# A change to a kernel

A Trainium2 kernel in Tile for eight cores. Each change is traced through the code before it is run; then its result is given, and at the end why.

## The inputs

From the reference program:

~~~python
D_MODEL = 1024
BATCH = 1
SEQ = 1024
DEPTH = 1
CHUNK = 64
D_MIX = D_MODEL
RET_WIDTH = D_MIX // 2
RET_HEADS = 4
RET_DK = RET_WIDTH // RET_HEADS
RET_DV = RET_WIDTH // RET_HEADS
ROPE_BASE = 10000.0
GLA_WIDTH = D_MIX - RET_WIDTH
GLA_HEADS = 4
GLA_KEY_WIDTH = GLA_WIDTH // 2
GLA_DK = GLA_KEY_WIDTH // GLA_HEADS
GLA_DV = GLA_WIDTH // GLA_HEADS
GLA_GATE_RANK = 16
GLA_GATE_TAU = 16.0
D_FF = 4 * D_MODEL
LN_EPS = 1e-5
DEEPNORM_ALPHA = (2.0 * DEPTH) ** 0.25
DEEPNORM_BETA = (8.0 * DEPTH) ** -0.25
IN_SPLITS = (RET_WIDTH, RET_WIDTH, RET_WIDTH, RET_WIDTH,
             GLA_KEY_WIDTH, GLA_KEY_WIDTH, GLA_WIDTH, GLA_WIDTH, GLA_GATE_RANK)
D_IN_PROJ = sum(IN_SPLITS)
VALUE_SLOTS = (2, 6)
kernel_name = 'hybrid_retention_gla_deepnorm_adaln'
_first_inputs = setup_float32
_narrow_inputs = setup_float32
~~~

The reference program's inputs, by name, type and shape, before any split over the cores:

~~~text
x: bfloat16 [1, 1024, 1024]
c: bfloat16 [1, 1024]
w_ada: bfloat16 [1, 1024, 6144]
b_ada: bfloat16 [1, 6144]
w_in: bfloat16 [1, 1024, 3600]
ret_norm_w: bfloat16 [1, 512]
gla_gate_w: bfloat16 [1, 16, 256]
gla_gate_b: bfloat16 [1, 256]
gla_norm_w: bfloat16 [1, 512]
w_out: bfloat16 [1, 1024, 1024]
ln1_w: bfloat16 [1, 1024]
ln1_b: bfloat16 [1, 1024]
w_ff1: bfloat16 [1, 1024, 4096]
w_ff2: bfloat16 [1, 4096, 1024]
ln2_w: bfloat16 [1, 1024]
ln2_b: bfloat16 [1, 1024]
~~~

## The kernel

This version passes the check below.

~~~python
import functools
import math
import numpy as np
import ml_dtypes
import concourse.bass as bass
import concourse.tile as tile
from concourse import mybir
from concourse.libnrt import (
    PhysicalAddress,
    get_dma_mask_from_physical,
    logical_to_physical_core_id,
)
BF = mybir.dt.bfloat16
F32 = mybir.dt.float32
U16 = mybir.dt.uint16
ACTF = mybir.ActivationFunctionType
ALU = mybir.AluOpType
POOL = mybir.EngineType.Pool
NCORES = 8
ALPHA = 2.0 ** 0.25
EPS = 1e-5
CLAMP = 85.0 * 16.0
def input_shard_spec():
    tok = ("core_a", "core_b")
    return {
        "x": (None, tok, None),
        "w_ff1": (None, None, "hbm"),
        "w_ff2": (None, None, "hbm"),
        "ret_norm_w": (None, "hbm"),
        "gla_norm_w": (None, "hbm"),
        "gla_gate_w": (None, None, "hbm"),
        "gla_gate_b": (None, "hbm"),
        "ln2_w": (None, "hbm"),
        "ln2_b": (None, "hbm"),
    }
@functools.cache
def _phys(node, logical):
    return logical_to_physical_core_id(logical, node, trn_type="TRN2")
@functools.cache
def _engines(node, base, src, dsts):
    ps = _phys(node, base + src)
    legal = []
    for d in dsts:
        m = get_dma_mask_from_physical(ps, _phys(node, base + d))
        legal.append([e for e in range(16) if m >> e & 1])
    taken = [[] for _ in dsts]
    free = set(range(16))
    far = [i for i in range(len(dsts)) if len(legal[i]) < 16]
    near = [i for i in range(len(dsts)) if len(legal[i]) == 16]
    for group in (far, near):
        pool = [e for e in range(16) if e in free and all(e in legal[i] for i in group)]
        for n, i in enumerate(group):
            k = len(pool) // len(group)
            taken[i] = pool[n * k : n * k + k]
            free -= set(taken[i])
    return tuple(sum(1 << e for e in t) for t in taken)
def _tables():
    f = np.float32
    bf = ml_dtypes.bfloat16
    gam = 1.0 - 2.0 ** (-5.0 - np.arange(4, dtype=np.float64))
    t = np.arange(128, dtype=np.float64)
    inv = 1.0 / (10000.0 ** np.linspace(0.0, 1.0, 64, dtype=np.float32))
    s_, t_ = np.meshgrid(t, t, indexing="ij")
    same = (s_ // 64) == (t_ // 64)
    before = (s_ // 64) < (t_ // 64)
    tab = np.zeros((8, 128, 416), f)
    for r in range(8):
        g, h = r // 2, r % 2
        blocks = (1 - h, h)
        for j in range(2):
            gm = gam[2 * h + j]
            tab[r, :, 0 + j] = gm ** (127 - t)
            for s in range(2):
                tab[r, :, 2 + 2 * s + j] = gm ** (255 - 128 * blocks[s] - t)
                for i in range(3):
                    tab[r, :, 10 + 6 * s + 2 * i + j] = gm ** (256 * i + 128 * blocks[s])
            tab[r, :, 6 + j] = EPS * 128.0 / gm ** (2 * (t + 1))
            tab[r, :, 8 + j] = EPS * 64.0
            lg = math.log(gm)
            e = np.where(same, np.abs(t_ - s_) - t_ - 1, np.where(before, -s_ - 1, 0))
            tab[r, :, 32 + 128 * j : 160 + 128 * j] = np.where(same | before, np.exp(lg * e), 0.0)
        rope = np.zeros((128, 2, 2, 64), bf)
        for s in range(2):
            tab[r, :, 22 + 2 * s] = blocks[s]
            tab[r, :, 23 + 2 * s] = 1 - blocks[s]
            ang = (g * 256 + blocks[s] * 128 + t)[:, None].astype(f) * inv[None, :].astype(f)
            rope[:, s, 0] = np.cos(ang)
            rope[:, s, 1] = np.sin(ang)
        tab[r, :, 288:416] = rope.reshape(128, 256).view(f)
    seg = (s_ // 32) == (t_ // 32)
    lower = seg & (s_ <= t_)
    upper = seg & (s_ > t_)
    m1 = (lower | ((same | before) & ~seg)).astype(np.uint16)
    m2 = upper.astype(np.uint16)
    ident = np.eye(128, dtype=bf).view(np.uint16)
    return tab, np.concatenate([ident, m1, m2], 1)
def kernel(tc, ins, outs):
    nc = tc.nc
    out = outs[0]
    PE, ACT, DVE, GP, SP = nc.tensor, nc.scalar, nc.vector, nc.gpsimd, nc.sync
    tab_np, con_np = _tables()
    tab_d = nc.inline_tensor(tab_np, name="rank_tab")
    con_d = nc.inline_tensor(con_np, name="const_tab")
    pid = nc.sync.partition_id()
    hh = pid % 2
    oh = 1 - hh
    gg = pid // 2
    x, c, w_ada, b_ada, w_in = ins["x"], ins["c"], ins["w_ada"], ins["b_ada"], ins["w_in"]
    w_out, w_ff1, w_ff2 = ins["w_out"], ins["w_ff1"], ins["w_ff2"]
    from contextlib import ExitStack
    with ExitStack() as st:
        cp = st.enter_context(tc.tile_pool(name="const", bufs=1))
        wk = st.enter_context(tc.tile_pool(name="work", bufs=2))
        sm = st.enter_context(tc.tile_pool(name="small", bufs=4))
        pacc = st.enter_context(tc.tile_pool(name="pacc", bufs=4, space=bass.MemoryType.PSUM))
        ptr = st.enter_context(tc.tile_pool(name="ptr", bufs=2, space=bass.MemoryType.PSUM))
        po = st.enter_context(tc.tile_pool(name="po", bufs=1, space=bass.MemoryType.PSUM))
        def T(shape, dt, name):
            return cp.tile(shape, dt, name=name)
        ovl = st.enter_context(tc.tile_pool(name="ovl", bufs=1))
        def V(shape, dt, name, off):
            return ovl.tile(shape, dt, name=name, offset=off * 1024)
        modA = T([128, 8, 2], F32, "modA")
        modB = T([128, 8, 4], F32, "modB")
        urec = T([128, 3, 386], BF, "urec")
        mixR = T([128, 4, 128], BF, "mixR")
        hF = [[T([128, 16, 128], BF, f"hF{b}{i}") for i in range(2)] for b in range(2)]
        u2R = T([128, 8, 128], BF, "u2R")
        x1o = T([128, 2, 512], F32, "x1o")
        stR = [T([128, 12 + 6 * (b > 0)], F32, f"stR{b}") for b in range(3)]
        og = [[T([128, 4, 2, 256], BF, f"og{b}{c}") for c in range(2)] for b in range(2)]
        shared = [modA, modB, urec, mixR, u2R, x1o, *hF[0], *hF[1], *stR, *og[0], *og[1]]
        cc = st.enter_context(
            tc.collective(
                replica_groups=[list(range(8))],
                shared_outs=[t[:] for t in shared],
                sems=17,
            )
        )
        S_MODA, S_MODB, S_ST, S_MIX, S_U2, S_X1, S_H00, S_H01, S_H10, S_H11, S_S0, S_S1, S_S2, S_O00, S_O01, S_O10, S_O11 = cc.sems
        def arms():
            for arm in tc.SwitchCoreId([POOL], n=512):
                rank = arm.logical % 8
                yield arm.node_id_4, arm.logical - rank, rank
        def send(node, base, rank, sem, items):
            masks = _engines(node & 1, base, rank, tuple(d for d, _, _ in items))
            tr = []
            for (d, src, dst), m in zip(items, masks):
                pa = PhysicalAddress.from_phys(_phys(node & 1, base + d))
                tr.append(
                    bass.RemoteDMATransfer(
                        dma_engine_mask=m,
                        srcs=[src],
                        dsts=[bass.Dst(dst, rid=pa.rid, pnc=pa.pnc, write_sem=sem.sem)],
                    )
                )
            cc.remote_dma_fused(tr)
            return [bin(m).count("1") for m in masks]
        def exchange(sem, inc, acquire, plan):
            for node, base, rank in arms():
                send(node, base, rank, sem, plan(rank))
            if inc:
                cc.wait_inc(sem, inc, acquire=acquire)
        E_ = mybir.EngineType
        st.enter_context(tc.manual_schedule(engines={E_.PE, E_.SP, E_.Pool, E_.DVE, E_.Activation}))
        NOP = 64
        ACT.preload_act_table_set("natural_log_exp_and_others")
        c_sb = T([128, 8], BF, "c_sb")
        ACT.dma_start(c_sb[:], c[0, :].rearrange("(p k) -> p k", p=128))
        con = T([128, 384], U16, "con")
        ACT.dma_start(con[:], con_d[:, :])
        x_sb = V([128, 2, 1024], BF, "x_sb", 40)
        for b, off in enumerate((oh, hh)):
            SP.dma_start(x_sb[:, b, :], x[0, bass.ds(off * 128, 128), :])
        warm = T([128, 512], BF, "warm")
        GP.memset(warm[:], 0.0)
        epst = T([128, 1], F32, "epst")
        GP.memset(epst[:], EPS)
        sgl = T([128, 2, 2, 128], BF, "sgl")
        GP.memset(sgl[:], 0.0)
        us = T([128, 386], BF, "us")
        urx = T([128, 3, 256], BF, "urx")
        GP.memset(urx[:], 0.0)
        uf = T([128, 2, 512], BF, "uf")
        GP.memset(uf[:, :, 256:512], 0.0)
        wA = V([128, 8, 256], BF, "wA", 0)
        ada = w_ada[0].rearrange("(p k) n -> p k n", p=128)
        for k in range(0, 8, 4):
            SP.dma_start(wA[:, k : k + 4, :], ada[:, k : k + 4, bass.ds(pid * 256, 256)])
        ident = con[:, 0:128].bitcast(BF)
        gmask = con[:, 128:384].rearrange("p (m t) -> p m t", m=2)
        bA = T([128, 2], BF, "bA")
        SP.dma_start(bA[:], b_ada[0, bass.ds(pid * 256, 256)].rearrange("(t p) -> p t", p=128), allow_slow_non_contiguous=True)
        wi = w_in[0].rearrange("(k p) n -> p k n", p=128)
        def load(dst, src, n, step):
            for k in range(0, n, step):
                SP.dma_start(dst[:, k : k + step], src(k, k + step))
        w_glr = T([128, 240], BF, "w_glr")
        GP.memset(w_glr[:, 128:240], 0.0)
        GP.dma_start(w_glr[:, 0:128].rearrange("p (k n) -> p k n", k=8), wi[:, :, 3584:3600])
        w_gqk = [V([128, 8, 128], BF, f"w_gqk{j}", 4 - 4 * j) for j in range(2)]
        load(w_gqk[0], lambda a, b: wi[:, a:b, bass.ds(hh * 128 + 2048, 128)], 8, 4)
        gate_w = T([16, 128], BF, "gate_w")
        GP.dma_start(gate_w[:], ins["gla_gate_w"][0])
        gate_b = T([128, 1], BF, "gate_b")
        GP.dma_start(gate_b[:], ins["gla_gate_b"][0, :].rearrange("(p o) -> p o", o=1))
        load(w_gqk[1], lambda a, b: wi[:, a:b, bass.ds(hh * 128 + 2304, 128)], 8, 2)
        w_rqk = V([128, 8, 2, 256], BF, "w_rqk", 16)
        w_v = V([128, 8, 2, 256], BF, "w_v", 8)
        w_g = V([128, 8, 2, 256], BF, "w_g", 24)
        for j in range(2):
            load(w_rqk[:, :, j, :], lambda a, b: wi[:, a:b, bass.ds(hh * 256 + 512 * j, 256)], 8, 4)
        tab = T([128, 416], F32, "tab")
        SP.dma_start(tab[:], tab_d[bass.ds(pid, 1)].rearrange("o p n -> p (o n)"))
        rmask = tab[:, 32:288].rearrange("p (j t) -> p j t", j=2)
        rope = tab[:, 288:416].bitcast(BF).rearrange("p (b s c) -> p b s c", b=2, s=2)
        for j in range(2):
            load(w_v[:, :, j, :], lambda a, b: wi[:, a:b, bass.ds(hh * 256 + (1024 + 1536 * j), 256)], 8, 4)
        for j in range(2):
            load(w_g[:, :, j, :], lambda a, b: wi[:, a:b, bass.ds(hh * 256 + (1536 + 1536 * j), 256)], 8, 4)
        wB = V([128, 8, 512], BF, "wB", 32)
        load(wB, lambda a, b: ada[:, a:b, bass.ds(pid * 512 + 2048, 512)], 8, 1)
        bB = T([128, 4], BF, "bB")
        SP.dma_start(bB[:], b_ada[0, bass.ds(pid * 512 + 2048, 512)].rearrange("(t p) -> p t", p=128), allow_slow_non_contiguous=True)
        wn = T([128, 512], BF, "wn")
        for i, nm in enumerate(("ret_norm_w", "gla_norm_w")):
            SP.dma_start(wn[:, 256 * i : 256 * i + 256], ins[nm][0:1, :].broadcast_to([128, 256]))
        SP.nop(cycle_cnt=1400)
        wo = V([128, 8, 1024], BF, "wo", 55)
        wov = w_out[0].rearrange("(a h b p) n -> p a h b n", a=2, h=2, b=2, p=128)
        for ri, rv in ((1, oh), (0, hh)):
            for a in range(2):
                for b in range(2):
                    for ci in range(2):
                        SP.dma_start(
                            wo[:, 4 * ri + 2 * a + b, 512 * ci : 512 * ci + 512],
                            wov[:, a, bass.ds(rv, 1), b, 512 * ci : 512 * ci + 512].rearrange("p o n -> p (o n)"),
                        )
        l1w = T([128, 1024], BF, "l1w")
        l1b = T([128, 1024], BF, "l1b")
        for ci in range(2):
            cs_ = slice(512 * ci, 512 * ci + 512)
            SP.dma_start(l1w[:, cs_], ins["ln1_w"][0:1, cs_].broadcast_to([128, 512]))
            SP.dma_start(l1b[:, cs_], ins["ln1_b"][0:1, cs_].broadcast_to([128, 512]))
        wf1 = T([128, 8, 2048], BF, "wf1")
        f1v = w_ff1[0].rearrange("(k p) n -> p k n", p=128)
        for q in range(4):
            for k in range(8):
                SP.dma_start(wf1[:, k, 512 * q : 512 * q + 512], f1v[:, k, 512 * q : 512 * q + 512])
                SP.nop(cycle_cnt=NOP)
        l2w = T([128, 512], BF, "l2w")
        SP.dma_start(l2w[:], ins["ln2_w"][0:1, :].broadcast_to([128, 512]))
        l2b = T([128, 512], BF, "l2b")
        SP.dma_start(l2b[:], ins["ln2_b"][0:1, :].broadcast_to([128, 512]))
        LO, HI = slice(0, 64), slice(64, 128)
        l2h = V([128, 2, 256], BF, "l2h", 58)
        for i, nm in enumerate(("ln2_w", "ln2_b")):
            for c, pr in enumerate((LO, HI)):
                SP.dma_start(l2h[pr, i, :], ins[nm][0:1, 256 * c : 256 * c + 256].broadcast_to([64, 256]))
        def dummy(n):
            ps = pacc.tile([128, 512], F32, name="acc")
            for _ in range(n):
                PE.matmul(ps[:], lhsT=warm[:, 0:128], rhs=warm[:, 0:512], start=True, stop=True)
        def rsqrt(dst, var, scale=1.0, bias=None):
            l_ = sm.tile(list(dst.shape), F32, name="rs_l")
            ACT.activation(l_[:], var, ACTF.Ln, scale=scale, bias=0.0 if bias is None else bias)
            ACT.activation(dst, l_[:], ACTF.Exp, scale=-0.5)
        dummy(8)
        cs = T([128, 8], BF, "cs")
        ce = sm.tile([128, 8], F32, name="ce")
        DVE.tensor_scalar(ce[:], c_sb[:], -60.0, None, ALU.max)
        ACT.activation(ce[:], ce[:], ACTF.Exp, scale=-1.0)
        ACT.activation(ce[:], ce[:], ACTF.Ln, bias=1.0)
        ACT.activation(ce[:], ce[:], ACTF.Exp, scale=-1.0)
        DVE.tensor_tensor(cs[:], c_sb[:], ce[:], ALU.mult)
        def ada_mm(w, n):
            ps = pacc.tile([128, 512], F32, name="acc")
            for j in range(n):
                for k in range(8):
                    PE.matmul(ps[:, j : j + 1], lhsT=w[:, k, 128 * j : 128 * j + 128], rhs=cs[:, k : k + 1], start=k == 0, stop=k == 7)
            return ps
        xn = V([128, 2, 1024], BF, "xn", 44)
        D1 = 1.0 / 1024.0
        def sq(dst, src):
            jk = wk.tile([128, 1024], BF, name="xh")
            ACT.activation(jk[:, 0 : src.shape[-1]], src, ACTF.Square, scale=1.0 / 32.0, accum_out=dst)
        def rstd(m, q0, q1, nm):
            nv = sm.tile([128, 1], F32, name="nv" + nm)
            DVE.scalar_tensor_tensor(nv[:], m, m, q0, ALU.mult, ALU.subtract)
            rs = sm.tile([128, 1], F32, name="rs" + nm)
            rsqrt(rs[:], nv[:], scale=-1.0, bias=q1)
            return rs
        def norm_x(b, m, rs):
            DVE.tensor_scalar(xn[:, b, :], x_sb[:, b, :], m[:, 0:1], rs[:], ALU.subtract, ALU.mult)
        s6 = sm.tile([128, 12], F32, name="s6")
        for i in range(2):
            DVE.bn_stats(s6[:, 6 * i : 6 * i + 6], x_sb[:, 0, 512 * i : 512 * i + 512])
        mvx = sm.tile([128, 2], F32, name="mv")
        DVE.bn_aggr(mvx[:], s6[:])
        sx1 = sm.tile([128, 2], F32, name="sx1")
        sq(sx1[:, 1:2], x_sb[:, 1, :])
        jk = wk.tile([128, 1024], BF, name="xh")
        DVE.tensor_scalar(jk[:], x_sb[:, 1, :], D1, None, ALU.mult, ALU.add, accum_out=sx1[:, 0:1])
        rsx = sm.tile([128, 1], F32, name="rs")
        rsqrt(rsx[:], mvx[:, 1:2], bias=epst[:])
        mx1 = sx1
        rsx1 = rstd(sx1[:, 0:1], epst[:], sx1[:, 1:2], "x")
        mA = T([128, 2], F32, "mA")
        ps = ada_mm(wA, 2)
        norm_x(0, mvx, rsx)
        DVE.tensor_tensor(mA[:], ps[:, 0:2], bA[:], ALU.add)
        exchange(S_MODA, 16, [modA[:]], lambda r: [(d, mA[:], modA[:, r, :]) for d in range(8)])
        norm_x(1, mx1, rsx1)
        pts = [ptr.tile([128, 4, 256], BF, name="tr") for _ in range(2)]
        for b in range(2):
            for kt in range(8):
                PE.transpose(pts[kt // 4][:, kt % 4, 128 * b : 128 * b + 128], xn[:, b, 128 * kt : 128 * kt + 128], ident)
            if b == 0:
                dummy(1)
        dummy(2)
        sc1 = T([128, 8], F32, "sc1")
        mAf = modA[:].rearrange("p r t -> p (r t)")
        DVE.tensor_scalar(sc1[:], mAf[:, 8:16], 1.0, None, ALU.add)
        uT = V([128, 8, 256], BF, "uT", 48)
        KO = (0, 4, 1, 5, 2, 6, 3, 7)
        for kt in KO:
            if kt < 4:
                DVE.tensor_scalar(uT[:, kt, :], pts[kt // 4][:, kt % 4, :], sc1[:, kt : kt + 1], mAf[:, kt : kt + 1], ALU.mult, ALU.add)
            else:
                ACT.activation(uT[:, kt, :], pts[kt // 4][:, kt % 4, :], ACTF.Identity, bias=mAf[:, kt : kt + 1], scale=sc1[:, kt : kt + 1])
        ps = pacc.tile([128, 512], F32, name="acc")
        gqk_ps = pacc.tile([128, 512], F32, name="acc")
        for k in KO:
            PE.matmul(ps[:, 0:256], lhsT=w_glr[:, 16 * k : 16 * k + 128], rhs=uT[:, k, :], start=k == 0, stop=k == 7)
            PE.matmul(gqk_ps[:, 0:256], lhsT=w_gqk[0][:, k, :], rhs=uT[:, k, :], start=k == 0, stop=k == 7)
        glr = T([16, 256], BF, "glr")
        DVE.tensor_copy(glr[:], ps[0:16, 0:256])
        gbf = T([128, 1], F32, "gbf")
        DVE.tensor_copy(gbf[:], gate_b[:])
        zp = pacc.tile([128, 512], F32, name="acc")
        for k in range(8):
            PE.matmul(gqk_ps[:, 256:512], lhsT=w_gqk[1][:, k, :], rhs=uT[:, k, :], start=k == 0, stop=k == 7)
            if k == 3:
                PE.matmul(zp[:, 0:256], lhsT=gate_w[:], rhs=glr[:], start=True, stop=True)
        zm = T([128, 256], F32, "zm")
        DVE.tensor_scalar(zm[:], zp[:, 0:256], gbf[:], 0.0, ALU.add, ALU.min)
        za = T([128, 256], F32, "za")
        ACT.activation(za[:], zp[:, 0:256], ACTF.Abs, bias=gbf[:])
        ACT.activation(za[:], za[:], ACTF.Exp, scale=-1.0)
        ACT.activation(za[:], za[:], ACTF.Ln, bias=1.0)
        gqk = T([128, 2, 256], BF, "gqk")
        ACT.activation(gqk[:].rearrange("p a b -> p (a b)"), gqk_ps[:], ACTF.Copy)
        gq, gk = gqk[:, 0, :], gqk[:, 1, :]
        bb = T([128, 2, 128], F32, "bb")
        for b in range(2):
            DVE.tensor_tensor_scan(bb[:, b, :], zm[:, 128 * b : 128 * b + 128], za[:, 128 * b : 128 * b + 128], 0.0, ALU.add, ALU.subtract)
        I16 = 1.0 / 16.0
        bend = T([128, 2], F32, "bend")
        DVE.tensor_scalar(bend[:], bb[:, :, 127], I16, None, ALU.mult)
        es = T([128, 2, 128], BF, "es")
        for b in range(2):
            ACT.activation(es[:, b, :], bb[:, b, :], ACTF.Exp, scale=-I16, bias=bend[:, b : b + 1])
        ea = T([128, 5], F32, "ea")
        for i in range(2):
            DVE.tensor_scalar(ea[:, 2 * i : 2 * i + 2], tab[:, 22 + 2 * i : 24 + 2 * i], bend[:, 1 - i : 2 - i], None, ALU.mult)
        DVE.tensor_tensor(ea[:, 4:5], bend[:, 0:1], bend[:, 1:2], ALU.add)
        dec = T([128, 5], F32, "dec")
        ACT.activation(dec[:], ea[:], ACTF.Exp)
        eb = T([128, 256], BF, "eb")
        ACT.activation(eb[:], bb[:].rearrange("p b t -> p (b t)"), ACTF.Exp, scale=I16)
        dd = V([128, 3, 256], F32, "dd", 52)
        b4 = bb[:].rearrange("p b (c s) -> p (b c) s", c=2)
        b8 = bb[:].rearrange("p b (c s) -> p (b c) s", c=4)
        DVE.tensor_tensor(dd[:, 2, :].rearrange("p (b t) -> p b t", b=8), b8, b8[:, :, 15:16].broadcast_to([128, 8, 32]), ALU.subtract)
        DVE.tensor_scalar(dd[:, 2, :], dd[:, 2, :], CLAMP, -CLAMP, ALU.min, ALU.max)
        DVE.tensor_tensor(dd[:, 0, :].rearrange("p (b t) -> p b t", b=2), bb[:], bb[:, :, 63:64].broadcast_to([128, 2, 128]), ALU.subtract)
        DVE.tensor_tensor(dd[:, 1, :].rearrange("p (b t) -> p b t", b=4), b4, b4[:, :, 31:32].broadcast_to([128, 4, 64]), ALU.subtract)
        ks = T([128, 4, 128], BF, "ks")
        DVE.tensor_tensor(ks[:, 0:2, :], gk.rearrange("p (b t) -> p b t", b=2), es[:], ALU.mult)
        for i in range(2):
            DVE.tensor_scalar(ks[:, 2 + i, :], ks[:, i, :], dec[:, 2 * i + 1 : 2 * i + 2], None, ALU.mult)
        DVE.tensor_copy(us[:, 384:386], dec[:, 4:5].broadcast_to([128, 2]))
        rqs = V([128, 2, 512], BF, "rqs", 44)
        qk = V([128, 2, 512], BF, "qk", 4)
        kd = V([128, 2, 2, 2, 128], BF, "kd", 6)
        el = T([128, 2, 256], BF, "el")
        ep = T([128, 256], BF, "ep")
        em = T([128, 256], BF, "em")
        for b in range(2):
            ps = pacc.tile([128, 512], F32, name="acc")
            for j in range(2):
                for k in range(8):
                    PE.matmul(ps[:, 256 * j : 256 * j + 256], lhsT=uT[:, k, 128 * b : 128 * b + 128], rhs=w_rqk[:, k, j, :], start=k == 0, stop=k == 7)
            ACT.activation(rqs[:, b, :], ps[:], ACTF.Copy)
            if b == 0:
                ACT.activation(ep[:], dd[:, 2, :], ACTF.Exp, scale=I16)
                ACT.activation(em[:], dd[:, 2, :], ACTF.Exp, scale=-I16)
            else:
                ACT.activation(dd[:, 0:2, :], dd[:, 0:2, :], ACTF.Abs)
                ACT.activation(el[:], dd[:, 0:2, :], ACTF.Exp, scale=-I16)
            X = rqs[:, b, :].rearrange("p (j s c) -> p j s c", j=4, s=2)
            cosb = rope[:, b, 0, :].unsqueeze(1).broadcast_to([128, 8, 64])
            sinb = rope[:, b, 1, :].unsqueeze(1).broadcast_to([128, 4, 64])
            ra = wk.tile([128, 512], BF, name="ra")
            DVE.tensor_tensor(ra[:].rearrange("p (j c) -> p j c", j=8), rqs[:, b, :].rearrange("p (j c) -> p j c", j=8), cosb, ALU.mult)
            rb = wk.tile([128, 4, 2, 64], BF, name="rb")
            DVE.tensor_tensor(rb[:, :, 0, :], X[:, :, 1, :], sinb, ALU.mult)
            DVE.tensor_tensor(rb[:, :, 1, :], X[:, :, 0, :], sinb, ALU.mult)
            q4 = qk[:, b, :].rearrange("p (j s c) -> p j s c", j=4, s=2)
            a4 = ra[:].rearrange("p (j s c) -> p j s c", j=4, s=2)
            DVE.tensor_tensor(q4[:, :, 0, :], a4[:, :, 0, :], rb[:, :, 0, :], ALU.subtract)
            DVE.tensor_tensor(q4[:, :, 1, :], a4[:, :, 1, :], rb[:, :, 1, :], ALU.add)
            for j in range(2):
                kj = qk[:, b, 256 + 128 * j : 384 + 128 * j]
                DVE.tensor_scalar(kd[:, b, 1, j, :], kj, tab[:, 2 + 2 * b + j : 3 + 2 * b + j], None, ALU.mult)
        v = T([128, 2, 512], BF, "v")
        kst = T([128, 4, 128], BF, "kst")
        qkT = V([128, 2, 4, 128], BF, "qkT", 22)
        def prod(t_, a, e):
            DVE.tensor_tensor(t_, a, e, ALU.mult)
        def prod_tile(name):
            return T([128, 256], BF, name)
        gl = V([128, 8, 256], BF, "gl", 0)
        qp, km, qm, kp, q1, k1, q2, k2 = (gl[:, i, :] for i in range(8))
        qx = [prod_tile(f"qx{i}") for i in range(3)]
        qi = prod_tile("qi")
        GP.tensor_tensor(qi[:], gq, eb[:], ALU.mult)
        for i in range(2):
            GP.tensor_scalar(qx[0][:, 128 * i : 128 * i + 128], qi[:, 128 * i : 128 * i + 128], dec[:, 2 * i : 2 * i + 1], None, ALU.mult)
        GP.tensor_tensor(q2, gq, el[:, 1, :], ALU.mult)
        GP.tensor_tensor(k2, gk, el[:, 1, :], ALU.mult)
        GP.tensor_tensor(q1, gq, el[:, 0, :], ALU.mult)
        GP.tensor_tensor(k1, gk, el[:, 0, :], ALU.mult)
        def kd_own(b):
            for j in range(2):
                GP.tensor_scalar(kd[:, b, 0, j, :], qk[:, b, 256 + 128 * j : 384 + 128 * j], tab[:, j : j + 1], None, ALU.mult)
        def v_mm(b):
            ps = pacc.tile([128, 512], F32, name="acc")
            for j in range(2):
                for k in range(8):
                    PE.matmul(ps[:, 256 * j : 256 * j + 256], lhsT=uT[:, k, 128 * b : 128 * b + 128], rhs=w_v[:, k, j, :], start=k == 0, stop=k == 7)
            return ps
        def v_evac(b, ps):
            s2 = sm.tile([128, 2], F32, name="vsum")
            for j in range(2):
                ACT.activation(v[:, b, 128 * j : 128 * j + 128], ps[:, 128 * j : 128 * j + 128], ACTF.Copy, accum_out=s2[:, j : j + 1])
            ACT.activation(v[:, b, 256:512], ps[:, 256:512], ACTF.Copy)
            DVE.tensor_scalar(s2[:], s2[:], 1.0 / 128.0, None, ALU.mult)
            for j in range(2):
                o_ = v[:, b, 128 * j : 128 * j + 128]
                DVE.tensor_scalar(o_, o_, s2[:, j : j + 1], None, ALU.subtract)
        def qk_tr(b):
            pt = ptr.tile([128, 4, 256], BF, name="tr")
            for j in range(4):
                PE.transpose(pt[:, j, 0:128], qk[:, b, 128 * j : 128 * j + 128], ident)
            return pt
        def qk_evac(b, pt):
            ACT.activation(qkT[:, b], pt[:, :, 0:128], ACTF.Copy)
        def gla_scores():
            ps = [po.tile([128, 512], F32, name=f"o{j}") for j in range(2)]
            pr = [slice(0, 64), slice(64, 128)]
            jobs = []
            for b in range(2):
                bs = slice(128 * b, 128 * b + 128)
                jobs.append((slice(0, 128), bs, km, bs, qp, bs))
                jobs.append((slice(0, 128), slice(256 + 128 * b, 384 + 128 * b), kp, bs, qm, bs))
            for b in range(2):
                o = 128 * b
                jobs.append((slice(0, 64), slice(o + 64, o + 128), k1, slice(o, o + 64), q1, slice(o + 64, o + 128)))
            for b in range(2):
                for ch in range(2):
                    o, s0 = 128 * b + 64 * ch, 64 * ch
                    lo, hi = slice(o, o + 32), slice(o + 32, o + 64)
                    jobs.append((slice(s0, s0 + 32), hi, k2, lo, q2, hi))
                    jobs.append((slice(s0 + 32, s0 + 64), lo, k2, hi, q2, lo))
            for op, oc, kt, kc, qt, qc in jobs:
                for j in range(2):
                    PE.matmul(ps[j][op, oc], lhsT=kt[pr[j], kc], rhs=qt[pr[j], qc], start=True, stop=True)
            return ps
        def gla_mask(j, ps):
            for m in range(2):
                DVE.copy_predicated(sgl[:, j], gmask[:, m, :].unsqueeze(1).broadcast_to([128, 2, 128]), ps[:, 256 * m : 256 * m + 256].rearrange("p (b t) -> p b t", b=2))
        ps = v_mm(0)
        pt = ptr.tile([128, 4, 256], BF, name="tr")
        for i in range(4):
            PE.transpose(pt[:, i, 0:128], ks[:, i, :], ident)
        ptq = qk_tr(0)
        ACT.activation(kst[:], pt[:, :, 0:128], ACTF.Copy)
        v_evac(0, ps)
        qk_evac(0, ptq)
        qd = V([128, 2, 3, 2, 128], BF, "qd", 16)
        def decay_q(eng, b, i):
            for j in range(2):
                sc = tab[:, 10 + 6 * b + 2 * i + j : 11 + 6 * b + 2 * i + j]
                if eng is ACT:
                    ACT.activation(qd[:, b, i, j, :], qkT[:, b, j, :], ACTF.Copy, scale=sc)
                else:
                    eng.tensor_scalar(qd[:, b, i, j, :], qkT[:, b, j, :], sc, None, ALU.mult)
        decay_q(ACT, 0, 0)
        kd_own(0)
        ps = v_mm(1)
        ptq = qk_tr(1)
        sg = V([128, 2, 512], BF, "sg", 19)
        gcs = V([128, 2, 512], BF, "gcs", 46)
        def gates_mm(b, ps, js=(0, 1)):
            for j in js:
                for k in range(8):
                    PE.matmul(ps[:, 256 * j : 256 * j + 256], lhsT=uT[:, k, 128 * b : 128 * b + 128], rhs=w_g[:, k, j, :], start=k == 0, stop=k == 7)
        def gates_clamp(b, ps):
            DVE.tensor_scalar(gcs[:, b, :], ps[:], -60.0, None, ALU.max)
        def gates_act(b):
            ge = wk.tile([128, 512], F32, name="y")
            return (
                lambda: ACT.activation(ge[:], gcs[:, b, :], ACTF.Exp, scale=-1.0),
                lambda: ACT.activation(ge[:], ge[:], ACTF.Ln, bias=1.0),
                lambda: ACT.activation(sg[:, b, :], ge[:], ACTF.Exp, scale=-1.0),
            )
        def gates_w(b):
            gw = wk.tile([128, 512], BF, name="mx")
            GP.tensor_tensor(gw[:], gcs[:, b, :], wn[:], ALU.mult)
            return gw
        prod(qp, gq, ep[:])
        prod(km, gk, em[:])
        decay_q(DVE, 0, 1)
        decay_q(DVE, 0, 2)
        ur = pacc.tile([128, 512], F32, name="acc")
        ug = pacc.tile([128, 512], F32, name="acc")
        g_ps0 = pacc.tile([128, 512], F32, name="acc")
        gates_mm(0, g_ps0, js=(0,))
        v_evac(1, ps)
        prod(qm, gq, em[:])
        prod(kp, gk, ep[:])
        for b in range(2):
            PE.matmul(ug[:, 0:256], lhsT=kst[:, 2 + b, :], rhs=v[:, b, 256:512], start=b == 0, stop=b == 1)
        for j in range(2):
            cs_ = slice(128 * j, 128 * j + 128)
            for b in range(2):
                PE.matmul(ur[:, cs_], lhsT=kd[:, b, 1, j, :], rhs=v[:, b, cs_], start=b == 0, stop=b == 1)
        for j in range(2):
            pr = slice(64 * j, 64 * j + 64)
            ACT.activation(us[pr, 256:384], ug[pr, 128 * j : 128 * j + 128], ACTF.Copy)
        ACT.activation(us[:, 0:256], ur[:, 0:256], ACTF.Copy)
        def st_plan(r):
            g, h = r // 2, r % 2
            return [(2 * ((g + d) % 4) + h, us[:] if g + d < 4 else warm[:, 0:386], urec[:, d - 1, :]) for d in (1, 2, 3)]
        kd_own(1)
        exchange(S_ST, 0, None, st_plan)
        qk_evac(1, ptq)
        gl_ps = gla_scores()
        def ptr_f32():
            return ptr.tile([128, 4, 256], BF, name="tr")[:].rearrange("p a t -> p (a t)").bitcast(F32)
        ua = [pacc.tile([128, 512], F32, name="acc") for _ in range(2)]
        def uf_evac(b):
            fl = tab[:, 22 + 2 * (1 - b) : 23 + 2 * (1 - b)]
            ACT.activation(uf[:, 1 - b, 0:256], ua[b][:, 0:256], ACTF.Copy, scale=fl)
            for j in range(2):
                pr, gs = slice(64 * j, 64 * j + 64), slice(256 + 128 * j, 384 + 128 * j)
                ACT.activation(uf[pr, 1 - b, gs], ua[b][pr, gs], ACTF.Copy, scale=fl[pr])
        for b in (1, 0):
            for j in range(2):
                cs_ = slice(128 * j, 128 * j + 128)
                PE.matmul(ua[b][:, cs_], lhsT=kd[:, b, 0, j, :], rhs=v[:, b, cs_], start=True, stop=True)
            PE.matmul(ua[b][:, 256:512], lhsT=kst[:, b, :], rhs=v[:, b, 256:512], start=True, stop=True)
        ps = ptr_f32()
        for j in range(2):
            for b in range(2):
                PE.matmul(ps[:, 256 * j + 128 * b : 256 * j + 128 * b + 128], lhsT=qkT[:, b, 2 + j, :], rhs=qkT[:, b, j, :], start=True, stop=True)
        uf_evac(1)
        gla_mask(0, gl_ps[0])
        sr = V([128, 2, 2, 128], BF, "sr", 21)
        DVE.tensor_tensor(sr[:], ps.rearrange("p (j b t) -> p j b t", j=2, b=2), rmask.unsqueeze(2).broadcast_to([128, 2, 2, 128]), ALU.mult)
        gla_mask(1, gl_ps[1])
        decay_q(ACT, 1, 0)
        uf_evac(0)
        gates_mm(0, g_ps0, js=(1,))
        g_ps1 = pacc.tile([128, 512], F32, name="acc")
        decay_q(GP, 1, 1)
        cc.wait_inc(S_ST, 16, acquire=[urec[:]])
        for j in range(2):
            pr = slice(64 * j, 64 * j + 64)
            GP.tensor_copy(urx[pr, :, 128 * j : 128 * j + 128], urec[pr, :, 256:384])
        decay_q(GP, 1, 2)
        dmr = T([128, 2], F32, "dmr")
        DVE.tensor_copy(dmr[:], urec[:, 0:2, 384])
        DVE.tensor_scalar(qx[1][:], qx[0][:], dmr[:, 0:1], None, ALU.mult)
        DVE.tensor_scalar(qx[2][:], qx[1][:], dmr[:, 1:2], None, ALU.mult)
        gates_clamp(0, g_ps0)
        gw0 = gates_w(0)
        act0 = gates_act(0)
        mixO = [T([128, 4, 128], BF, f"mixO{b}") for b in range(2)]
        o_ps = [po.tile([128, 512], F32, name=f"o{b}")[:].rearrange("p (i e) -> p i e", i=4) for b in range(2)]
        def outputs(b):
            o = o_ps[b]
            for j in range(2):
                cs_ = slice(128 * j, 128 * j + 128)
                PE.matmul(o[:, j, :], lhsT=sr[:, j, b, :], rhs=v[:, b, cs_], start=True, stop=False)
                PE.matmul(o[:, j, :], lhsT=qkT[:, b, j, :], rhs=uf[:, b, cs_], start=False, stop=False)
                for i in range(3):
                    PE.matmul(o[:, j, :], lhsT=qd[:, b, i, j, :], rhs=urec[:, i, cs_], start=False, stop=i == 2)
            og_ = o[:, 2:4, :].rearrange("p j e -> p (j e)")
            PE.matmul(og_, lhsT=qi[:, 128 * b : 128 * b + 128], rhs=uf[:, b, 256:512], start=True, stop=False)
            for i in range(3):
                PE.matmul(og_, lhsT=qx[i][:, 128 * b : 128 * b + 128], rhs=urx[:, i, :], start=False, stop=False)
            for j in range(2):
                PE.matmul(o[:, 2 + j, :], lhsT=sgl[:, j, b, :], rhs=v[:, b, 256 + 128 * j : 384 + 128 * j], start=False, stop=j == 1)
        def gate_mul(b, gw):
            DVE.tensor_tensor(sg[:, b, :], sg[:, b, :], gw[:], ALU.mult)
        def norm_rs(ss):
            rs = sm.tile([128, 4], F32, name="hrs")
            rsqrt(rs[:], ss[:])
            return rs
        def norm_ss(b):
            ss = sm.tile([128, 4], F32, name="hss")
            s6 = sm.tile([128, 4, 6], F32, name="hs6")
            mv = sm.tile([128, 4, 2], F32, name="hmv")
            for i in range(4):
                DVE.bn_stats(s6[:, i, :], o_ps[b][:, i, :])
            for i in range(4):
                DVE.bn_aggr(mv[:, i, :], s6[:, i, :])
            ve = sm.tile([128, 4], F32, name="hve")
            DVE.tensor_tensor(ss[:], mv[:, :, 0], mv[:, :, 0], ALU.mult)
            DVE.tensor_tensor(ve[:], mv[:, :, 1], tab[:, 6:10], ALU.add)
            DVE.tensor_tensor(ss[:], ss[:], ve[:], ALU.add)
            return ss
        def norm_apply(b, rs):
            o = o_ps[b]
            mx = wk.tile([128, 512], BF, name="mx")
            pt = ptr.tile([128, 4, 256], BF, name="tr")
            for i in range(4):
                cs_ = slice(128 * i, 128 * i + 128)
                DVE.scalar_tensor_tensor(mx[:, cs_], o[:, i, :], rs[:, i : i + 1], sg[:, b, cs_], ALU.mult, ALU.mult)
            return mx, pt
        def mix_tr(b, mx, pt):
            for i in range(4):
                PE.transpose(pt[:, i, 0:128], mx[:, 128 * i : 128 * i + 128], ident)
            DVE.tensor_copy(mixO[b][:], pt[:, :, 0:128])
            if b == 0:
                for node, base, rank in arms():
                    send(node, base, rank, S_MIX, [(rank ^ 1, mixO[0][:], mixR[:])])
        gbc = V([128, 3, 512], BF, "gbc", 52)
        def gate_rows(q):
            ps = pacc.tile([128, 512], F32, name="acc")
            for i in range(4):
                col = (0, 4, 24)[q] + i
                PE.matmul(ps[:, 128 * i : 128 * i + 128], lhsT=gb[:, col : col + 1].broadcast_to([128, 128]), rhs=ident, start=True, stop=True)
            return lambda: ACT.activation(gbc[:, q, :], ps[:], ACTF.Copy)
        outputs(0)
        gates_mm(1, g_ps1)
        outputs(1)
        act0[0]()
        act0[1]()
        rs0 = norm_rs(norm_ss(0))
        act0[2]()
        gates_clamp(1, g_ps1)
        act1 = gates_act(1)
        act1[0]()
        act1[1]()
        gw1 = gates_w(1)
        gate_mul(0, gw0)
        mB = T([128, 4], F32, "mB")
        mb_ps = ada_mm(wB, 4)
        def mb_slot(r, d):
            return r if r < 6 else 6 + ((r % 2) ^ (d % 2))
        mxp0 = norm_apply(0, rs0)
        ss1 = sm.tile([128, 4], F32, name="hss")
        for i in range(4):
            jk = wk.tile([128, 1024], BF, name="xh")
            ACT.activation(jk[:, 0:128], o_ps[1][:, i, :], ACTF.Square, scale=128.0**-0.5, accum_out=ss1[:, i : i + 1])
        act1[2]()
        DVE.tensor_tensor(mB[:], mb_ps[:, 0:4], bB[:], ALU.add)
        exchange(S_MODB, 0, None, lambda r: [(d, mB[:], modB[:, mb_slot(r, d), :]) for d in range(8)])
        mix_tr(0, *mxp0)
        DVE.tensor_tensor(ss1[:], ss1[:], tab[:, 6:10], ALU.add)
        rs1 = norm_rs(ss1)
        dummy(5)
        cc.wait_inc(S_MODB, 16, acquire=[modB[:]])
        mBf = modB[:].rearrange("p r t -> p (r t)")
        sc2_ = T([128, 8], F32, "sc2")
        gb = T([128, 32], BF, "gb")
        GP.tensor_copy(gb[:], mBf)
        GP.tensor_scalar(sc2_[:], mBf[:, 16:24], 1.0, None, ALU.add)
        gate_mul(1, gw1)
        mxp1 = norm_apply(1, rs1)
        cc.wait_inc(S_MIX, 16, acquire=[mixR[:]])
        x1 = V([128, 1024], F32, "x1", 32)
        u2T = V([128, 8, 128], BF, "u2T", 48)
        z = V([128, 2, 512], F32, "z", 36)
        sz = sm.tile([128, 6], F32, name="sz")
        sx = sm.tile([128, 6], F32, name="sx")
        xh = wk.tile([128, 1024], BF, name="xh")
        C = [slice(0, 512), slice(512, 1024)]
        def wout(i):
            w = P[i].stop - P[i].start
            for kk in range(8):
                lh = mixR[:, kk - 4, :] if kk > 3 else mixO[1][:, kk, :]
                PE.matmul(pw[i][:, 0:w], lhsT=lh, rhs=wo[:, kk, P[i]], start=kk == 0, stop=kk == 7)
        P = [slice(0, 512), slice(512, 768), slice(768, 1024)]
        def stats(s6, nm):
            m = sm.tile([128, 1], F32, name="m" + nm)
            q = sm.tile([128, 1], F32, name="q" + nm)
            DVE.scalar_tensor_tensor(m[:], s6[:, 0:1], s6[:, 1:2], s6[:, 2:3], ALU.add, ALU.add)
            DVE.tensor_scalar(q[:], s6[:, 3:4], s6[:, 4:5], EPS, ALU.add, ALU.add)
            DVE.tensor_scalar(m[:], m[:], D1, None, ALU.mult)
            return m, rstd(m[:], q[:], s6[:, 5:6], nm)
        mix_tr(1, *mxp1)
        for q in range(2):
            gate_rows(q)()
        l1s = sm.tile([128, 1], F32, name="l1s")
        jk = wk.tile([128, 1024], BF, name="xh")
        ACT.activation(jk[:], l1b[:], ACTF.Copy, accum_out=l1s[:])
        zf = z[:].rearrange("p a n -> p (a n)")
        pw = [pacc.tile([128, 512], F32, name="acc") for _ in range(3)]
        y = [wk.tile([128, 512], F32, name="y") for _ in range(2)]
        for i in range(3):
            wout(i)
            ci = int(i > 0)
            cs_ = slice(P[i].start - 512 * ci, P[i].stop - 512 * ci)
            DVE.tensor_tensor(y[ci][:, cs_], pw[i][:, 0 : P[i].stop - P[i].start], gbc[:, ci, cs_], ALU.mult)
            DVE.scalar_tensor_tensor(zf[:, P[i]], x_sb[:, 1, P[i]], ALPHA, y[ci][:, cs_], ALU.mult, ALU.add, accum_out=sz[:, i : i + 1])
            sq(sz[:, 3 + i : 4 + i], zf[:, P[i]])
        gate_rows(2)()
        g2h = V([128, 256], BF, "g2h", 59)
        for c, pr in enumerate((LO, HI)):
            ACT.activation(g2h[pr], gbc[pr, 2, 256 * c : 256 * c + 256], ACTF.Copy)
        dummy(22)
        m, rs = stats(sz, "a")
        st_ = sm.tile([128, 2], F32, name="st")
        for ci in range(2):
            DVE.scalar_tensor_tensor(zf[:, C[ci]], zf[:, C[ci]], m[:], l1w[:, C[ci]], ALU.subtract, ALU.mult, accum_out=st_[:, ci : ci + 1])
        m2 = sm.tile([128, 1], F32, name="mb")
        for i in range(3):
            DVE.scalar_tensor_tensor(x1[:, P[i]], zf[:, P[i]], rs[:], l1b[:, P[i]], ALU.mult, ALU.add)
            sq(sx[:, i : i + 1], x1[:, P[i]])
            if i == 0:
                DVE.scalar_tensor_tensor(m2[:], st_[:, 0:1], st_[:, 1:2], rs[:], ALU.add, ALU.mult)
            elif i == 1:
                DVE.tensor_scalar(m2[:], m2[:], l1s[:], D1, ALU.add, ALU.mult)
        q = sm.tile([128, 1], F32, name="qb")
        nvb = sm.tile([128, 1], F32, name="nvb")
        DVE.scalar_tensor_tensor(nvb[:], m2[:], m2[:], epst[:], ALU.mult, ALU.subtract)
        DVE.tensor_scalar(xh[:, C[0]], x1[:, C[0]], m2[:], None, ALU.subtract)
        DVE.scalar_tensor_tensor(q[:], sx[:, 0:1], sx[:, 1:2], nvb[:], ALU.add, ALU.subtract)
        DVE.tensor_scalar(xh[:, C[1]], x1[:, C[1]], m2[:], None, ALU.subtract)
        rs2 = sm.tile([128, 1], F32, name="rsb")
        rsqrt(rs2[:], q[:], bias=sx[:, 2:3])
        dg = T([128, 128], BF, "dg")
        DVE.tensor_scalar(dg[:], ident, rs2[:], None, ALU.mult)
        for kk in range(2):
            pt = ptr.tile([128, 4, 256], BF, name="tr")[:].rearrange("p a t -> p (a t)").bitcast(F32).rearrange("p (a t) -> p a t", a=4)
            for k in range(4):
                kt = 4 * kk + k
                PE.matmul(pt[:, k, :], lhsT=xh[:, 128 * kt : 128 * kt + 128], rhs=dg[:], start=True, stop=True)
            for k in range(4):
                kt = 4 * kk + k
                if kk == 0:
                    DVE.tensor_scalar(u2T[:, kt, :], pt[:, k, :], sc2_[:, kt : kt + 1], mBf[:, 8 + kt : 9 + kt], ALU.mult, ALU.add)
                else:
                    ACT.activation(u2T[:, kt, :], pt[:, k, :], ACTF.Identity, bias=mBf[:, 8 + kt : 9 + kt], scale=sc2_[:, kt : kt + 1])
        exchange(S_U2, 0, None, lambda r: [(r ^ 1, u2T[:], u2R[:])])
        exchange(S_X1, 0, None, lambda r: [(d, x1[:, C[d % 2]], x1o[:, r % 2, :]) for d in (r, r ^ 1)])
        cc.wait_inc(S_U2, 16, acquire=[u2R[:]])
        wf2 = [V([128, 16, 512], BF, f"wf2{i}", 16 * i) for i in range(2)]
        f2v = w_ff2[0].rearrange("(h k p) n -> p h k n", h=2, p=128)
        for i in range(2):
            for k in range(16):
                SP.dma_start(wf2[i][:, k, :], f2v[:, i, k])
                SP.nop(cycle_cnt=4 * NOP)
        S_H = ((S_H00, S_H01), (S_H10, S_H11))
        def ff1_k(ps, u, q, i, k):
            PE.matmul(
                ps[:, 128 * i : 128 * i + 128],
                lhsT=wf1[:, k, 512 * q + 128 * i : 512 * q + 128 * i + 128],
                rhs=u[:, k, :],
                start=k == KO[0],
                stop=k == KO[-1],
            )
        def ff1_mm(u, q, ps=None):
            i0 = 0 if ps is None else 1
            ps = pacc.tile([128, 512], F32, name="acc") if ps is None else ps
            for i in range(i0, 4):
                for k in KO:
                    ff1_k(ps, u, q, i, k)
            return ps
        def h_wait(b, i):
            cc.wait_inc(S_H[b][i], 32, acquire=[hF[b][i][:]])
        def ff1_out(own, q, ps):
            rl = wk.tile([128, 512], BF, name="rl")
            ACT.activation(rl[:], ps[:], ACTF.Relu)
            hs = wk.tile([128, 4, 128], BF, name="hs")
            DVE.tensor_tensor(hs[:].rearrange("p a t -> p (a t)"), rl[:], rl[:], ALU.mult)
            for node, base, rank in arms():
                b, i = (rank if own else rank ^ 1) % 2, rank % 2
                send(node, base, rank, S_H[b][i], [(d, hs[:], hF[b][i][:, 4 * q : 4 * q + 4, :]) for d in (rank, rank ^ 1)])
        f = [pacc.tile([128, 512], F32, name="acc") for _ in range(3)]
        for k in KO:
            for q in range(3):
                ff1_k(f[q], u2T, q, 0, k)
        for q in range(4):
            ff1_out(True, q, ff1_mm(u2T, q, f[q] if q < 3 else None))
        cc.wait_inc(S_X1, 16, acquire=[x1o[:]])
        x1h = V([128, 2, 256], F32, "x1h", 56)
        for hf in range(2):
            for c, pr in enumerate((LO, HI)):
                SP.dma_start(x1h[pr, hf, :], x1o[64 * hf : 64 * hf + 64, 1, 256 * c : 256 * c + 256])
        h_wait(0, 0)
        h_wait(1, 1)
        for q in range(4):
            ff1_out(False, q, ff1_mm(u2R, q))
        h_wait(0, 1)
        h_wait(1, 0)
        ov = out[0].rearrange("(g b p) (s c n) -> b c p g s n", g=4, b=2, s=2, c=2)
        def arrived(sem, dst):
            for node, base, rank in arms():
                if rank == 0:
                    tot = sum(bin(_engines(node & 1, base, r, (0,))[0]).count("1") for r in range(8))
                    cc.wait_inc(sem, tot, acquire=[dst[:]])
                else:
                    GP.nop()
        def piece(sem, src, dst):
            for node, base, rank in arms():
                send(node, base, rank, sem, [(0, src[:], dst[:, rank // 2, rank % 2, :])])
        def ln2_stats(s24):
            mv = sm.tile([128, 2], F32, name="mv")
            DVE.bn_aggr(mv[:], s24[:])
            rs = sm.tile([128, 1], F32, name="rs")
            rsqrt(rs[:], mv[:, 1:2], bias=epst[:])
            return mv, rs
        def ln2(o, zz, mv, rs, w, b):
            DVE.scalar_tensor_tensor(zz, zz, mv[:, 0:1], w, ALU.subtract, ALU.mult)
            DVE.scalar_tensor_tensor(o, zz, rs[:, 0:1], b, ALU.mult, ALU.add)
        z2 = wk.tile([128, 512], F32, name="z2")
        y = wk.tile([128, 512], F32, name="y")
        s24 = T([128, 24], F32, "s24")
        ps = pacc.tile([128, 512], F32, name="acc")
        for k in range(32):
            PE.matmul(ps[:], lhsT=hF[0][k // 16][:, k % 16, :], rhs=wf2[k // 16][:, k % 16, :], start=k == 0, stop=k == 31)
        DVE.tensor_tensor(y[:], ps[:], gbc[:, 2, :], ALU.mult)
        DVE.scalar_tensor_tensor(z2[:], x1o[:, 0, :], ALPHA, y[:], ALU.mult, ALU.add)
        for e in range(2):
            DVE.bn_stats(s24[:, 6 * e : 6 * e + 6], z2[:, 256 * e : 256 * e + 256])
        exchange(S_S0, 16, [stR[0][:]], lambda r: [(r ^ 1, s24[:, 0:12], stR[0][:])])
        DVE.tensor_copy(s24[:, 12:24], stR[0][:])
        mv, rs = ln2_stats(s24)
        ob = [wk.tile([128, 256], BF, name=f"ob{c}") for c in range(2)]
        for c in range(2):
            hs = slice(256 * c, 256 * c + 256)
            ln2(ob[c][:], z2[:, hs], mv, rs, l2w[:, hs], l2b[:, hs])
            piece((S_O00, S_O01)[c], ob[c], og[0][c])
            if c:
                arrived(S_O00, og[0][0])
        arrived(S_O01, og[0][1])
        for c in range(2):
            for s in range(2):
                for g in range(2):
                    gs = slice(2 * g, 2 * g + 2)
                    SP.dma_start(ov[0, c, :, gs, s, :], og[0][c][:, gs, s, :], cond=pid == 0)
        zh = [wk.tile([128, 256], F32, name="zh") for _ in range(2)]
        sh = [T([128, 24], F32, f"sh{hf}") for hf in range(2)]
        for hf in range(2):
            ps = pacc.tile([128, 512], F32, name="acc")
            ts_ = slice(64 * hf, 64 * hf + 64)
            for k in (*range(16, 32), *range(16)):
                for c, pr in enumerate((LO, HI)):
                    PE.matmul(
                        ps[pr, 0:256],
                        lhsT=hF[1][k // 16][:, k % 16, ts_],
                        rhs=wf2[k // 16][:, k % 16, 256 * c : 256 * c + 256],
                        start=k == 16,
                        stop=k == 15,
                    )
            y = wk.tile([128, 512], F32, name="y")
            DVE.tensor_tensor(y[:, 0:256], ps[:, 0:256], g2h[:], ALU.mult)
            DVE.scalar_tensor_tensor(zh[hf][:], x1h[:, hf, :], ALPHA, y[:, 0:256], ALU.mult, ALU.add)
            DVE.bn_stats(sh[hf][:, 0:6], zh[hf][:])
            st_, a = stR[1 + hf], sh[hf]
            exchange(
                (S_S1, S_S2)[hf],
                0,
                None,
                lambda r, st_=st_, a=a: [
                    (r ^ 1, a[:, 0:6], st_[:, 0:6]),
                    (r, a[LO, 0:6], st_[HI, 6:12]),
                    (r, a[HI, 0:6], st_[LO, 6:12]),
                    (r ^ 1, a[LO, 0:6], st_[HI, 12:18]),
                    (r ^ 1, a[HI, 0:6], st_[LO, 12:18]),
                ],
            )
            if hf == 0:
                cc.wait_inc(S_S1, 15, acquire=[stR[1][:]])
        oh_ = [wk.tile([128, 256], BF, name=f"ob{hf}") for hf in range(2)]
        for hf in range(2):
            if hf:
                cc.wait_inc(S_S2, 15, acquire=[stR[2][:]])
            DVE.tensor_copy(sh[hf][:, 6:24], stR[1 + hf][:])
            mv, rs = ln2_stats(sh[hf])
            ln2(oh_[hf][:], zh[hf][:], mv, rs, l2h[:, 0, :], l2h[:, 1, :])
            piece((S_O10, S_O11)[hf], oh_[hf], og[1][hf])
        for hf in range(2):
            arrived((S_O10, S_O11)[hf], og[1][hf])
            for c, pr in enumerate((LO, HI)):
                for s in range(2):
                    SP.dma_start(ov[1, c, 64 * hf : 64 * hf + 64, :, s, :], og[1][hf][pr, :, s, :], cond=pid == 0)
~~~

## The check

Each version is built for the chip and then run in the instruction-level simulator with its race detector on. The run must end, and the outputs must be finite and agree with the reference within bounds. A version can fail by a data race, a semaphore race, a deadlock, NaN or inf, wrong values, a read of memory that it has not written, or a refusal by the build. The simulator fills memory that was never written with NaN and refuses most reads of bytes that still belong to an earlier tile. Tile gives a tile its slot at its first write; tiles of one tag take their slots in the order in which the code first writes them, while other ready work may be reordered; a deadlock over slots is found when the kernel is built. The race detector takes semaphore waits and drains, with what follows from them, as order. Queue order serves between TensorE's matmuls and transposes, except in the row-tile case below; on another engine it does not order a compute instruction's write after an earlier compute instruction's read, whatever the distance. It also counts as data races, when nothing orders them, two engines on one PSUM bank and 32-partition quadrant, reads included; two matmuls from different row tiles of one tiling mode into one bank and quadrant; and two Pool instructions in which different Q7 cores both read or both write the same 16 partitions, the cores being counted from each operand's start partition. A wait on an engine's compute instruction covers its earlier compute instructions. Most reads of SBUF or PSUM bytes last written under another tensor's name are refused, padding included.

## Change 1, to the kernel above

~~~diff
--- before.py
+++ after.py
@@ -179,8 +179,6 @@
         sgl = T([128, 2, 2, 128], BF, "sgl")
         GP.memset(sgl[:], 0.0)
         us = T([128, 386], BF, "us")
-        urx = T([128, 3, 256], BF, "urx")
-        GP.memset(urx[:], 0.0)
         uf = T([128, 2, 512], BF, "uf")
         GP.memset(uf[:, :, 256:512], 0.0)
         wA = V([128, 8, 256], BF, "wA", 0)
@@ -576,9 +574,6 @@
         g_ps1 = pacc.tile([128, 512], F32, name="acc")
         decay_q(GP, 1, 1)
         cc.wait_inc(S_ST, 16, acquire=[urec[:]])
-        for j in range(2):
-            pr = slice(64 * j, 64 * j + 64)
-            GP.tensor_copy(urx[pr, :, 128 * j : 128 * j + 128], urec[pr, :, 256:384])
         decay_q(GP, 1, 2)
         dmr = T([128, 2], F32, "dmr")
         DVE.tensor_copy(dmr[:], urec[:, 0:2, 384])
@@ -600,7 +595,9 @@
             og_ = o[:, 2:4, :].rearrange("p j e -> p (j e)")
             PE.matmul(og_, lhsT=qi[:, 128 * b : 128 * b + 128], rhs=uf[:, b, 256:512], start=True, stop=False)
             for i in range(3):
-                PE.matmul(og_, lhsT=qx[i][:, 128 * b : 128 * b + 128], rhs=urx[:, i, :], start=False, stop=False)
+                for j in range(2):
+                    pr = slice(64 * j, 64 * j + 64)
+                    PE.matmul(o[:, 2 + j, :], lhsT=qx[i][pr, 128 * b : 128 * b + 128], rhs=urec[pr, i, 256:384], start=False, stop=False)
             for j in range(2):
                 PE.matmul(o[:, 2 + j, :], lhsT=sgl[:, j, b, :], rhs=v[:, b, 256 + 128 * j : 384 + 128 * j], start=False, stop=j == 1)
         def gate_mul(b, gw):
@@ -808,6 +805,7 @@
             ff1_out(False, q, ff1_mm(u2R, q))
         h_wait(0, 1)
         h_wait(1, 0)
+        pid_a = ACT.partition_id()
         ov = out[0].rearrange("(g b p) (s c n) -> b c p g s n", g=4, b=2, s=2, c=2)
         def arrived(sem, dst):
             for node, base, rank in arms():
@@ -899,4 +897,5 @@
             arrived((S_O10, S_O11)[hf], og[1][hf])
             for c, pr in enumerate((LO, HI)):
                 for s in range(2):
-                    SP.dma_start(ov[1, c, 64 * hf : 64 * hf + 64, :, s, :], og[1][hf][pr, :, s, :], cond=pid == 0)
+                    eng, p_ = ((SP, pid), (ACT, pid_a))[s]
+                    eng.dma_start(ov[1, c, 64 * hf : 64 * hf + 64, :, s, :], og[1][hf][pr, :, s, :], cond=p_ == 0)
~~~

### Trace

1. The diff, in order.
   - Hunk 1 drops the const tile `urx` ([128, 3, 256] BF, 1536 bytes per partition) and its Pool memset.
   - Hunk 2 drops two Pool copies from `urec[pr, :, 256:384]` into diagonal blocks of `urx`.
   - Hunk 3, in `outputs(b)`, replaces three matmuls of 128 rows by 256 columns into `og_` with six of 64 rows by 128 columns into `o[:, 2 + j, :]`, with `qx[i][pr, ...]` stationary and `urec[pr, i, 256:384]` moving.
   - Hunk 4 adds `pid_a = ACT.partition_id()`.
   - Hunk 5 issues the last output DMAs with `s` = 1 from ACT under `pid_a`, and those with `s` = 0 from SP.

2. Hunks 1 and 2: does anything still read `urx`? The memset, the copies and the old matmul in `outputs` are its only printed uses, and all three go. The wait `cc.wait_inc(S_ST, 16, acquire=[urec[:]])` stays where it was. Space only shrinks.

3. Hunk 3, data: who writes `urec[pr, i, 256:384]` before the PE reads it? `st_plan` sends `us[:]` or `warm[:, 0:386]` into `urec[:, d - 1, :]`, 386 columns, so every column of the three slots is filled. In `us`, the rows of `pr` at columns 256 to 383 come from `ug[pr, 128 * j : 128 * j + 128]`, so rows 0-63 hold head 0 and rows 64-127 hold head 1. The acquire covers all of `urec`, and `outputs` already reads `urec[:, i, cs_]` on the PE for the retention part. The new read falls under the same acquired tile.

4. Hunk 3, arithmetic: is the product the same? Old `urx[:, i, :]` was block diagonal: rows 0-63 filled columns 0-127, rows 64-127 filled columns 128-255, the rest zero. Hence column block j was the sum over rows `pr` alone of `qx[i][pr]` times `urec[pr, i, 256:384]`. The new call with j = 0 takes rows 0-63 into `o[:, 2, :]`, and with j = 1 rows 64-127 into `o[:, 3, :]`. The values agree term for term. Shapes: lhsT 64 by 128, rhs 64 by 128, out 128 by 128. Both operands start at 0 or at 64, which match each other and are legal row positions.

5. Hunk 3, accumulate bits: `start=True` of the `qi` matmul over `og_` writes columns 256-511 of the bank on four quadrants and sets their bits. The six new calls carry `start=False`, so they add. The closing `sgl` matmuls then add with `stop=j == 1`. No new `start` clears the bank midway, so the sums stand when the matmuls run one after another.

6. Hunk 3, placement in the array: which bank do the six share? `o_ps[b]` is `po.tile([128, 512], F32, name=f"o{b}")`, 2048 bytes per partition, which is one whole bank. `o[:, 2, :]` is bytes 1024-1535 and `o[:, 3, :]` bytes 1536-2047 of that bank. Each output covers partitions 0-127, hence all four quadrants. Trip b = 0, i = 0: j = 0 has its stationary operand on partitions 0-63 (row tile at 0, 64 rows), j = 1 on 64-127 (row tile at 64, 64 rows). Trip i = 1 repeats the pair, as does i = 2; b = 1 does so in the other bank. These are two row tiles of one tiling mode, writing one bank and the same quadrants.

7. Does anything order j = 0 against j = 1 in step 6? Both are TensorE instructions issued back to back: (i=0, j=0), (i=0, j=1), (i=1, j=0), and so on, with no wait between the two of one `i`. The Trainium skill's PSUM page says that different row tiles may not access one PSUM bank at once, that the ISA does not restrict it, and that software must synchronise them; it measured a collision for two such writes in one bank and quadrant. The check itself says that queue order serves between TensorE's matmuls and transposes, "except in the row-tile case below". Tile gives two TensorE instructions on a bank queue order only, so it adds no semaphore here. Disjoint columns do not help, since the rule goes by bank and quadrant.

8. Could the kernel's other half-row matmuls show that such pairs are ordered after all? `gla_scores` also issues j = 0 on rows 0-63 and j = 1 on rows 64-127, but into `ps[j]`, with `ps = [po.tile([128, 512], F32, name=f"o{j}") for j in range(2)]`: two tiles, two banks. Its row tiles are kept apart by bank, whereas the new code puts both in `o_ps[b]`. That pattern therefore gives no cover. The old `og_` matmul used all 128 rows, a single row tile, and raised no such question. In the new code the full-array `qi` matmul before and the `sgl` matmul after bracket the six, but nothing stands inside them.

9. Hunk 4: is `pid_a` usable? It is read on ACT after `h_wait(1, 0)` and only compared in a condition, with the same form that SP has for `pid`. It touches no tile.

10. Hunk 5: do the ACT stores read settled data? `arrived((S_O10, S_O11)[hf], og[1][hf])` acquires the whole `og[1][hf]` before the loop, and both engines' stores follow it. For `hf` = 0 and `hf` = 1 the pieces have been computed and sent in the earlier loop, so an ACT store held for arrivals has none of this core's activations behind it. The destinations of `s` = 0 and `s` = 1 are different column halves in `ov`, so the SP and ACT stores do not overlap in DRAM. A DMA from ACT is an ordinary hardware-generated one, and it neither transposes nor casts.

11. Weighing: hunks 1, 2, 4 and 5 leave no open access, and the arithmetic of hunk 3 holds. What remains is step 6: in both calls of `outputs`, on every core and every schedule, matmuls from row tile 0 and row tile 64 write all four quadrants of one bank with only queue order between them. The expected first failure is a data race reported on the `po` bank of `o0`, in `outputs(0)`.

Verdict before the run: it fails with a data race (chance of passing: 4 in 100).

### Result

The version failed with a data race.

~~~text
concourse.bass_interp.WorkerRaceCondition: Worker process crashed during simulation: 1 (exit code 1), 5 (exit code 1), 7 (exit code 1)
Worker 1 raised bass_rust.PsumBankConflict: PSUM bank conflict (core 0): PE WRITE(o0_1753) and the earlier PE WRITE(o0_1753) both use PSUM bank 6, partitions 0-31, and nothing orders them: the earlier instruction is PE instruction #432 and engine PE is only synchronized with PE instructions through #392. PSUM collision: two Tensor Engine matmuls from different row tiles (stationary operands at SBUF partitions 0 and 64, tiling mode 64x128) write the same PSUM bank quadrant (partitions 0-127 and 0-127) without ordering. The PE array runs different row tiles of one tiling mode concurrently; on tr [cut]
Prior Instruction I-1767 :  PE Matmult out=[dt.float32@o0_1753_set+256:[[512, 128], [1, 128]]] in=[dt.bfloat16@urec_119_set+256:[[1158, 64], [1, 128]], dt.bfloat16@qx0_1045_set:[[256, 64], [1, 128]]] start_tensor_calc=False stop_tensor_calc=False tile_size=(64, 128) tile_position=(0, 0) ldweights=False  layer=timed_kernel
Current Instruction I-1768 :  PE Matmult out=[dt.float32@o0_1753_set+384:[[512, 128], [1, 128]]] in=[dt.bfloat16@urec_119_set+74368:[[1158, 64], [1, 128]], dt.bfloat16@qx0_1045_set+16384:[[256, 64], [1, 128]]] start_tensor_calc=False stop_tensor_calc=False tile_size=(64, 128) tile_position=(64, 0) ldweights=False  layer=timed_kernel
Prior Instruction Traceback:
File "kernel.py", line 644, in kernel
outputs(0)
File "kernel.py", line 600, in outputs
PE.matmul(o[:, 2 + j, :], lhsT=qx[i][pr, 128 * b : 128 * b + 128], rhs=urec[pr, i, 256:384], start=False, stop=False)
~~~

## Trying a fix

Steps 6 and 7 found it: I-1767 (row 0, `qx0`, offset 256) and I-1768 (row 64, offset 384) write `o0_1753`, bank 6, unordered. A repair needs one row tile: zero-padding `qx` per head allows 128-row matmuls reading `urec` directly, without `urx` or another bank.

~~~diff
--- before.py
+++ after.py
@@ -421,9 +421,8 @@
         gl = V([128, 8, 256], BF, "gl", 0)
         qp, km, qm, kp, q1, k1, q2, k2 = (gl[:, i, :] for i in range(8))
-        qx = [prod_tile(f"qx{i}") for i in range(3)]
+        qx = [T([128, 2, 256], BF, f"qx{i}") for i in range(3)]
+        GP.memset(qx[0][:], 0.0)
         qi = prod_tile("qi")
         GP.tensor_tensor(qi[:], gq, eb[:], ALU.mult)
-        for i in range(2):
-            GP.tensor_scalar(qx[0][:, 128 * i : 128 * i + 128], qi[:, 128 * i : 128 * i + 128], dec[:, 2 * i : 2 * i + 1], None, ALU.mult)
         GP.tensor_tensor(q2, gq, el[:, 1, :], ALU.mult)
         GP.tensor_tensor(k2, gk, el[:, 1, :], ALU.mult)
@@ -576,4 +575,8 @@
         cc.wait_inc(S_ST, 16, acquire=[urec[:]])
         decay_q(GP, 1, 2)
+        for j in range(2):
+            pr = slice(64 * j, 64 * j + 64)
+            for i in range(2):
+                DVE.tensor_scalar(qx[0][pr, j, 128 * i : 128 * i + 128], qi[pr, 128 * i : 128 * i + 128], dec[pr, 2 * i : 2 * i + 1], None, ALU.mult)
         dmr = T([128, 2], F32, "dmr")
         DVE.tensor_copy(dmr[:], urec[:, 0:2, 384])
@@ -597,6 +600,5 @@
             for i in range(3):
                 for j in range(2):
-                    pr = slice(64 * j, 64 * j + 64)
-                    PE.matmul(o[:, 2 + j, :], lhsT=qx[i][pr, 128 * b : 128 * b + 128], rhs=urec[pr, i, 256:384], start=False, stop=False)
+                    PE.matmul(o[:, 2 + j, :], lhsT=qx[i][:, j, 128 * b : 128 * b + 128], rhs=urec[:, i, 256:384], start=False, stop=False)
             for j in range(2):
                 PE.matmul(o[:, 2 + j, :], lhsT=sgl[:, j, b, :], rhs=v[:, b, 256 + 128 * j : 384 + 128 * j], start=False, stop=j == 1)
~~~

All six matmuls now use the full array, so queue order serves. The zero rows of `qx[0]` stay zero through both `dmr` products and cancel the other head's finite `urec` rows. The three `qx` tiles grow by 1536 bytes together, exactly what `urx` freed. The half-partition writes run on DVE, which avoids the Pool core hazard. The remaining risk is the conditional ACT stores, which the first fault may have hidden; it looks small. Chance of passing: 87 in 100.

The patched version passed the check.

The pass confirms the full-array form, a cure with no added wait between the matmuls; the patched version was not run on a chip. It gives up the half-height operands and splits the `qx[0]` scaling into four DVE writes. "A repair needs one row tile" is too strong: separate banks, or a wait between the row tiles, would also do. The `qx[0]` memset and the ACT stores were not tested alone.

## Why change 1 failed

The deciding rule stands in the Trainium skill's PSUM page and in the message: different row tiles may not access one PSUM bank at once, and software must order them. Before the change, each matmul into `og_` used all 128 rows, a single row tile, so queue order was enough. A chip would be harmed: that page measured error 1004 for such writes into one bank and quadrant at four or more fp32 columns, and these have 128. This kernel on a chip: not run.

The trace in hindsight. The forecast was right. Steps 6 and 7 decided it, and the failure came where step 11 placed it, in `outputs(0)`. Step 8 correctly set `gla_scores` apart, since its `j` picks a separate tile.

Step 10 holds in "none of this core's activations behind it": in the last loop only the hf = 1 stores with `s` = 1 follow the hf = 0 ones on the ACT queue, and these are DMA starts, not activations. Step 9's `pid_a` and step 10's ACT stores stand unchanged in the patched version, so the pass settles them for the simulator.

To carry over. When a full-height matmul is split into partial-row operands starting at different partitions, check whether the pieces write one PSUM bank and quadrant: disjoint columns and TensorE queue order do not separate row tiles of one tiling mode.
